# A change to a kernel

A Trainium2 kernel in Tile. Each change is traced through the code before it is run; then its result is given, and at the end why.

## The inputs

From the reference program:

~~~python
D_MODEL = 2048
BATCH = 1
SEQ = 256
DEPTH = 2
NSA_HEADS = 8
NSA_KV_HEADS = 2
NSA_HEAD_DIM = 64
NSA_GROUP = NSA_HEADS // NSA_KV_HEADS
NSA_WIDTH = NSA_HEADS * NSA_HEAD_DIM
NSA_KV_WIDTH = NSA_KV_HEADS * NSA_HEAD_DIM
CMP_LEN = 32
CMP_STRIDE = 16
CMP_HIDDEN = 256
SLC_BLOCK = 64
SLC_TOPK = 16
WINDOW = 512
Q_BLOCK = 128
ROPE_THETA = 500000.0
ROPE_DIMS = NSA_HEAD_DIM // 4
S5_WIDTH = 512
S5_GROUP_CH = 16
S5_GROUPS = S5_WIDTH // S5_GROUP_CH
S5_STATE = 64
GDN_HEADS = 8
GDN_HEAD_DIM = 128
GDN_WIDTH = GDN_HEADS * GDN_HEAD_DIM
GDN_CONV = 4
GDN_CHUNK = 64
MIX_WIDTH = NSA_WIDTH + S5_WIDTH + GDN_WIDTH
D_FF = 5504
FFN_CONV = 3
EPS = 1e-6
NEG_BIG = -1e30
IN_SPLITS = (NSA_WIDTH,) + (NSA_KV_WIDTH,) * 6 + (3 * NSA_HEADS, S5_WIDTH, 3 * GDN_WIDTH, GDN_WIDTH, GDN_HEADS, GDN_HEADS)
IN_COLS = sum(IN_SPLITS)
kernel_name = 'hymba_nsa_s5_gdn_convffn'
~~~

The reference program's inputs, by name, type and shape:

~~~text
x: float32 [1, 256, 2048]
attn_norm: float32 [2, 2048]
w_in: float32 [2, 2048, 5928]
nsa_q_norm: float32 [2, 64]
nsa_kc_norm: float32 [2, 64]
nsa_ks_norm: float32 [2, 64]
nsa_kw_norm: float32 [2, 64]
cmp_pe: float32 [2, 32, 64]
cmp_k_w1: float32 [2, 32, 64, 256]
cmp_k_w2: float32 [2, 256, 64]
cmp_v_w1: float32 [2, 32, 64, 256]
cmp_v_w2: float32 [2, 256, 64]
nsa_out_norm: float32 [2, 512]
s5_lam_re: float32 [2, 32, 64]
s5_lam_im: float32 [2, 32, 64]
s5_log_dt: float32 [2, 32]
s5_b_re: float32 [2, 32, 64, 16]
s5_b_im: float32 [2, 32, 64, 16]
s5_c_re: float32 [2, 32, 16, 64]
s5_c_im: float32 [2, 32, 16, 64]
s5_d: float32 [2, 512]
s5_w_glu: float32 [2, 512, 512]
s5_out_norm: float32 [2, 512]
gdn_conv: float32 [2, 4, 3072]
gdn_a_log: float32 [2, 8]
gdn_dt_bias: float32 [2, 8]
gdn_norm: float32 [2, 128]
w_out: float32 [2, 2048, 2048]
ffn_norm: float32 [2, 2048]
ffn_w_in: float32 [2, 2048, 11008]
ffn_conv: float32 [2, 3, 11008]
ffn_conv_b: float32 [2, 11008]
ffn_w_out: float32 [2, 5504, 2048]
~~~

## The kernel

This version passes the check below. Parts that the changes do not touch are left out, as marked.

~~~python
import numpy as np
import concourse.bass as bass
import concourse.tile as tile
from concourse import mybir
F32 = mybir.dt.float32
F32R = mybir.dt.float32r
BF16 = mybir.dt.bfloat16
AF = mybir.ActivationFunctionType
OP = mybir.AluOpType
AX = mybir.AxisListType
PSUM = bass.MemoryType.PSUM
DEPTH = 2
D = 2048
T = 256
KT = D // 128
FF = 5504
NF = FF // 128
EPS = 1e-6
# ... lines 19 to 24 left out
BASE = 16
LEVELS = (32, 64, 128)
C_Q, C_KC, C_VC, C_KS, C_VS, C_KW, C_VW = 0, 512, 640, 768, 896, 1024, 1152
C_NG, C_U, C_QKV, C_Z, C_A, C_B = 1280, 1304, 1816, 4888, 5912, 5920
def _cut(kts, n):
# ... lines 30 to 32 left out
    out, at = [], 0
    for i in range(m):
        w = q + (i < r)
        out.append(kts[at:at + w])
        at += w
    return out
def _gemm_parts(kts):
    return _cut(kts, 8)
def _weights():
# ... lines 42 to 62 stand in the diff
                u.append((("wo", o, c, i), len(p) * 128))
    for hf, fs in enumerate(HALVES):
        for f in fs:
            for s in "gu":
                for i, p in enumerate(_gemm_parts(range(KT))):
                    u.append((("f" + s, f, i), len(p) * 128))
        for c in range(16):
            for i, p in enumerate(_gemm_parts(fs)):
                u.append((("fo", hf, c, i), len(p) * 128))
    off, at = {}, 0
    for k, n in u:
        off[k] = (at, n)
        at += 128 * n
    return off, at
def _pack_weights(inp, l, off, total):
    out = np.empty(total, np.float32)
    def put(key, a):
        o, n = off[key]
        out[o:o + 128 * n].reshape(128, n)[...] = a.reshape(128, n)
    w = inp["w_in"][l].reshape(KT, 128, -1).transpose(1, 0, 2)
    xs = np.r_[C_VS:C_VS + 128, C_VW:C_VW + 128, C_NG:C_NG + 24, C_A:C_A + 8, C_B:C_B + 8]
    for i, (a, b) in enumerate(XS_KT):
        put(("xs", i), w[:, a:b, xs])
    heads = np.arange(64)
    def cols(key, idx, src, kts):
        for i, p in enumerate(_gemm_parts(kts)):
            put(key + (i,), src[:, p[0]:p[-1] + 1, idx])
    r = np.arange(128)
    for nm, c in (("kc", C_KC), ("vc", C_VC), ("ks", C_KS), ("kw", C_KW)):
# ... lines 92 to 111 left out
    for o, ks in enumerate(OUT_KT):
# ... lines 113 to 123 left out
def _place(items):
    off, at = {}, 0
# ... lines 126 to 209 left out
def _s5_mats(inp, l):
    out = np.zeros((4, 2, 64, 16, 2, 16), np.float32)
    for i, nm in enumerate(("b_re", "b_im", "c_re", "c_im")):
# ... lines 213 to 218 left out
class _K:
# ... lines 220 to 230 left out
    def tap(self, name, src):
        if name in self.taps:
# ... lines 233 to 245 stand in the diff
        nc.vector.tensor_scalar(t, ps[:, 0:2], scale, eps, OP.mult, OP.add)
        r = self.small([2], "ts_r")
# ... lines 248 to 254 stand in the diff
    def split_to(self, hi, lo, src):
        self.nc.scalar.activation(out=hi, in_=src, func=AF.Copy)
        self.nc.vector.tensor_tensor(lo, src, hi.bitcast(F32), OP.subtract)
    def load(self, key):
        o, n = self.woff[key]
        w = self.ap[f"w{self.l}"]
        raw = self.wp.tile([128, 1024], F32, name="raw", tag="raw", bufs=3)
        self.nc.sync.dma_start(raw[:, :n], bass.AP(tensor=w.tensor, offset=o, ap=[[n, 128], [1, n]]))
        return raw, n
    def weight(self, key):
        raw, n = self.load(key)
        hi = self.wp.tile([128, 1024], F32R, name="whi", tag="whi")
        lo = self.wp.tile([128, 1024], F32R, name="wlo", tag="wlo")
        self.split_to(hi[:, :n], lo[:, :n], raw[:, :n])
        return hi, lo
    def product(self, key, kts, xh, xl):
        ps = self.psg.tile([128, 512], F32, name="gps", tag="g")[:, 0:256]
        parts = _gemm_parts(kts)
        n, i = len(list(kts)), 0
        for j, part in enumerate(parts):
            hi, lo = self.weight(key + (j,))
            for m, k in enumerate(part):
                h, o = hi[:, 128 * m:128 * m + 128], lo[:, 128 * m:128 * m + 128]
                self.mm(ps, h, xh[k], start=(i == 0), stop=False)
                self.mm(ps, h, xl[k], start=False, stop=False)
# ... lines 280 to 288 stand in the diff
                for t in range(2):
                    s = slice(128 * t, 128 * t + 128)
# ... lines 291 to 296 stand in the diff
        xh, xl = [], []
        for k in range(KT):
            h = self.xp.tile([128, T], F32R, name="xh", tag="xh")
            o = self.xp.tile([128, T], F32R, name="xl", tag="xl")
            nc.scalar.activation(out=h, in_=self.x[k], func=AF.Identity, scale=self.p(gain, k))
            nc.vector.scalar_tensor_tensor(o, self.x[k], self.p(gain, k), h.bitcast(F32), OP.mult, OP.subtract)
            xh.append(h)
            xl.append(o)
        return xh, xl
    def squares(self):
        return self.xp.tile([128, T], F32, name="acc", tag="acc", bufs=1)
    def add_square(self, acc, k):
        nc = self.nc
        if k == 0:
            nc.gpsimd.tensor_tensor(acc, self.x[0], self.x[0], OP.mult)
            return
# ... lines 313 to 318 stand in the diff
        R = self.xp.tile([128, T], F32, name="R", tag="R", bufs=1)
        self.nc.scalar.activation(out=R, in_=ps[:, 0:256], func=AF.Copy)
        return t, r, R
    def conv(self, ps, R, tap, n, bias, pool, name):
# ... lines 323 to 326 left out
        if bias is None:
            nc.scalar.activation(out=a, in_=p, func=AF.Identity, scale=tap(n - 1))
        else:
            nc.scalar.activation(out=a, in_=p, func=AF.Identity, scale=tap(n - 1), bias=bias)
# ... lines 331 to 333 left out
    def ffn(self, last):
        nc, tc = self.nc, self.tc
        xh, xl = self.xparts("fn")
        _, _, R = self.norm(self.acc)
        with tc.tile_pool(name="ffn", bufs=2, reuse_waits="tile") as fp, \
                tc.tile_pool(name="ffg", bufs=23, reuse_waits="tile") as gp:
            for hf, fs in enumerate(HALVES):
                gh, gl = {}, {}
                for f in fs:
                    out = []
                    for s, j in (("g", f), ("u", NF + f)):
                        ps = self.product(("f" + s, f), range(KT), xh, xl)
# ... lines 346 to 361 left out
    def out_proj(self, o, xh, xl):
        nc = self.nc
        if o:
            self.acc = self.squares()
        for c in range(16):
            ps = self.product(("wo", o, c), OUT_KT[o], xh, xl)
            nc.vector.tensor_tensor(self.x[c], ps, self.x[c], OP.add)
            if o:
                self.add_square(self.acc, c)
    def later(self, *fs):
        self.queue.extend(fs)
    def step(self, n=1):
        for _ in range(min(n, len(self.queue))):
            self.queue.pop(0)()
    def pool(self, name, bufs, side="left", **k):
        p = self.tc.tile_pool(name=name, bufs=bufs, side=side, reuse_waits="tile", **k)
# ... lines 378 to 380 left out
    def mixers(self, xh, xl, kept):
        nc, tc = self.nc, self.tc
        mx = self.mx
        self.queue = []
        self.er, self.r, self.R = self.norm(self.acc)
        self.og = mx.tile([128, 2, 1024], F32, name="og")
# ... lines 387 to 391 left out
        self.zr = mx.tile([128, 2], F32, name="zr")
# ... lines 393 to 409 stand in the diff
                self.step(per)
# ... lines 411 to 416 stand in the diff
        raw = {}
        for nm in ("kc", "vc", "ks", "kw"):
            ps = self.product((nm,), range(KT), xh, xl)
            raw[nm] = self.ns.tile([128, T], F32, name="nraw", tag="nraw", bufs=3)
# ... lines 421 to 439 stand in the diff
        for k in OUT_KT[0]:
            mh[k], ml[k] = part("xh"), part("xl")
# ... lines 442 to 448 stand in the diff
                                        self.og[:, a, 128 * (h + e):128 * (h + e) + 128], self.c("ident"))
            for e in range(2):
                self.split_to(mh[8 + h + e], ml[8 + h + e], pt[:, 256 * e:256 * e + 256])
        self.out_proj(0, mh, ml)
        for g in OUT_KT[1]:
            mh[g], ml[g] = part("xh"), part("xl")
# ... lines 455 to 459 left out
        self.tap("og", self.og)
        self.close(nsa)
    def small_columns(self, ps):
        nc = self.nc
        lg = self.small([2, 40], "lg")
        for a in range(2):
            r = self.r[:, a:a + 1]
            nc.scalar.activation(out=self.vns[:, a, :], in_=ps[a][:, 0:256], func=AF.Identity, scale=r)
            nc.vector.tensor_scalar(lg[:, a, :], ps[a][:, 256:296], r, None, OP.mult)
        th = self.small([2, 24], "th")
        nc.scalar.activation(out=th, in_=lg[:, :, 0:24], func=AF.Tanh, scale=0.5)
        nc.vector.tensor_scalar(self.gates, th, 0.5, 0.5, OP.mult, OP.add)
        tb = self.small([2, 8], "tb")
        nc.scalar.activation(out=tb, in_=lg[:, :, 32:40], func=AF.Tanh, scale=0.5)
# ... lines 474 to 498 left out
    def windows(self, nm, raw):
        nc = self.nc
        t2 = self.ns.tile([128, 2, T], F32, name="t2" + nm)
        for kv in range(2):
            src = raw[64 * kv:64 * kv + 64, :]
            nc.gpsimd.dma_start(t2[0:64, kv, 0:240], src[:, 0:240])
            nc.gpsimd.dma_start(t2[64:128, kv, 0:240], src[:, 16:256])
            nc.vector.tensor_copy(t2[:, kv, 240:256], self.p("pe"))
# ... lines 507 to 513 stand in the diff
                w, _ = self.load(("w1" + s, q))
                for i in range(4):
                    ii = 4 * q + i
                    self.mm(hp[0:32, 256 * j:256 * j + 256], t2[:, :, ii], w[:, 256 * i:256 * i + 256],
                            start=(ii == 0), stop=(ii == 15))
# ... lines 519 to 535 stand in the diff
                            start=(f == 0), stop=(f == 1))
            self.vcm = self.ns.tile([128, 128], F32, name="vcm")
            nc.vector.tensor_scalar(self.vcm[0:15, :], vp[0:15, 0:128], 0.5, None, OP.mult)
            kc = self.ns.tile([128, 16], F32, name="kcm")
# ... lines 540 to 557 stand in the diff
            nc.vector.tensor_tensor(self.kcm[:, 0:15], kc[:, 0:15], sq[:, 0:15], OP.add)
    def gelu2(self, out, src, pool, name, shape):
# ... lines 560 to 563 left out
        nc.scalar.activation(out=a, in_=src, func=AF.Square)
        nc.vector.tensor_scalar(a, a, 0.044715, 1.0, OP.mult, OP.add)
        nc.vector.tensor_tensor(a, a, x, OP.mult)
        nc.scalar.activation(out=a, in_=a, func=AF.Tanh, scale=float(np.sqrt(2.0 / np.pi)))
        flat = out if len(out.shape) == 2 else out.rearrange("p a b -> p (a b)")
        nc.vector.scalar_tensor_tensor(flat, a, 1.0, x, OP.add, OP.mult)
# ... lines 570 to 576 stand in the diff
            nc.vector.tensor_tensor(t, rp.rearrange("p (a t) -> p a t", a=2), bc(self.c("rs")), OP.mult)
            nc.gpsimd.tensor_tensor(x[:, j:j + 2, :], x[:, j:j + 2, :], bc(self.c("rc")), OP.mult)
            nc.vector.tensor_tensor(x[:, j:j + 2, :], x[:, j:j + 2, :], t, OP.add)
# ... lines 580 to 586 stand in the diff
            for a in range(2):
                self.mm(st[:, 4 * j + 2 * a:4 * j + 2 * a + 2], sq[:, 128 * a:128 * a + 128], self.c("blk2"))
        f = self.ns.tile([128, 2, 2, 2], F32, name="kf")
# ... lines 590 to 596 stand in the diff
                for kv in range(2):
                    self.mm(fp[64 * kv:64 * kv + 64, o:o + 128], f[:, j, a, kv:kv + 1].to_broadcast([128, 64]),
                            self.c("ident"))
        for j, (k, g) in enumerate(((ks, "gks"), (kw, "gkw"))):
            nc.vector.scalar_tensor_tensor(kk[:, j, :], k, self.p(g), fp[:, 256 * j:256 * j + 256], OP.mult, OP.mult)
        self.rope(kk, 2, self.ns)
# ... lines 603 to 606 left out
    def nsa_query(self, g, ps):
        nc = self.nc
# ... lines 609 to 615 stand in the diff
    def nsa_attend(self):
# ... lines 617 to 622 left out
        for a in range(2):
            v = lambda t: t[:, a].rearrange("p g k -> p (g k)")
# ... lines 625 to 631 stand in the diff
                for g in range(4):
                    self.mm(cs[kv][:, a, g, 0:15], self.qr[r, g, 128 * a:128 * a + 128], self.kcm[r, 0:15])
        pc = ns.tile([128, 2, 8, 15], F32, name="pc")
        for a in range(2):
# ... lines 636 to 639 left out
            for kv in range(2):
                nc.vector.tensor_tensor(w[:, 4 * kv:4 * kv + 4], cs[kv][:, a, :, 0:15],
                                        sc[:, a, :, kv:kv + 1].to_broadcast([128, 4, 15]), OP.mult)
            nc.vector.tensor_tensor(w, w, msk("cadd"), OP.add)
            m = self.small([8], "cm")
            nc.vector.tensor_reduce(m, w, AX.X, OP.max)
# ... lines 646 to 648 left out
            nc.vector.tensor_reduce(m, w, AX.X, OP.add)
# ... lines 650 to 656 left out
        for a in range(2):
            nk = 128 * (a + 1)
# ... lines 659 to 665 stand in the diff
                nc.scalar.activation(out=t[0:15, :], in_=ct[0:15, :], func=AF.Copy)
                cts.append(t)
            for r, t in zip(halves, cts):
                self.mm(O[r, :], self.vcm[0:15, r], t[0:15, :], start=True, stop=False)
# ... lines 670 to 676 stand in the diff
                            self.mnegb.rearrange("p (o k) -> p o k", o=1).to_broadcast([128, 2, 128]),
# ... lines 678 to 680 left out
                    nc.vector.tensor_reduce(mx, s, AX.X, OP.max)
                    nc.vector.tensor_scalar(mx, mx, scal, -1.0, OP.mult, OP.mult)
                    p = ns.tile([128, 2, T], F32, name="pp", tag="pp", bufs=8)
                    ls = self.small([2], "ls")
                    for b in range(2):
                        nc.scalar.activation(out=p[:, b, 0:nk], in_=s[:, b, :], func=AF.Exp, scale=scal,
# ... lines 687 to 693 left out
            for b in range(2):
# ... lines 695 to 701 stand in the diff
                        t = ns.tile([128, 512], F32, name="pt", tag="pt", bufs=3)
                        if kv:
                            nc.vector.tensor_copy(t, tp)
                        else:
                            nc.scalar.activation(out=t, in_=tp, func=AF.Copy)
                        pts.append(t)
                    for kv, r in enumerate(halves):
                        self.mm(O[r, :], self.vns[:, kt, 128 * b + 64 * kv:128 * b + 64 * kv + 64], pts[kv],
                                start=False, stop=(b == 1 and kt == a))
            sq = ns.tile([128, 512], F32, name="osq", tag="rt", bufs=2)
# ... lines 712 to 723 stand in the diff
            for g in range(4):
# ... lines 725 to 731 stand in the diff
        b_re, b_im = self.s5t(), self.s5t()
        self.cm = s5.tile([128, 2, 16, 32], F32, name="cm")
        nc.scalar.dma_start(b_re, src[:, 0])
        nc.scalar.dma_start(b_im, src[:, 1])
        nc.scalar.dma_start(self.cm, src[:, 2:4])
        c_im = self.cm[:, 1]
        b_re, b_im = [t.rearrange("p (q h) -> p q h", q=16) for t in (b_re, b_im)]
        st = lambda n: self.sm.tile([128, 16], F32, name="s5" + n, tag="s5" + n, bufs=1)
        tt, ts, stt = nc.vector.tensor_tensor, nc.vector.tensor_scalar, nc.vector.scalar_tensor_tensor
        lre, lim = self.p("lre"), self.p("lim")
        dt, mag, th = st("dt"), st("mag"), st("th")
# ... lines 743 to 746 left out
        k = st("k")
# ... lines 748 to 753 left out
        sn, cs, t = st("sn"), st("cs"), st("t")
        nc.scalar.activation(out=sn, in_=th, func=AF.Sin)
        nc.scalar.activation(out=t, in_=th, func=AF.Sin, scale=0.5)
        tt(t, t, t, OP.mult)
        ts(cs, t, -2.0, 1.0, OP.mult, OP.add)
        br, bi, den, nr, cr, ci = st("br"), st("bi"), st("den"), st("nr"), st("cr"), st("ci")
# ... lines 760 to 786 left out
        for j in range(2):
            pt = self.mps()
# ... lines 789 to 794 left out
        pw = [(st("pc0"), st("ps0")), (st("pc1"), st("ps1"))]
        nc.vector.memset(tb[:, 0, :, 0:1], 1.0)
        nc.vector.memset(tb[:, 1, :, 0:1], 0.0)
        pc, pq = cs, sn
        n = 1
        t2 = st("t2")
        while n < SCAN:
# ... lines 802 to 821 left out
            pc, pq = nc_, ns_
# ... lines 823 to 843 stand in the diff
        pr = 4 * ct + q
        r = slice(32 * q, 32 * q + 32)
        bu = self.mps()
        for j in range(2):
            self.mm(bu[:, 256 * j:256 * j + 256], self.bt[r, j, ct, :], self.uT[r, ct, :])
# ... lines 849 to 856 left out
        W = s5.tile([128, 512], F32, name="tW", tag="tW", bufs=1)
        mg = self.mag[:, pr:pr + 1].to_broadcast([128, SCAN])
        ini = [0.0, 0.0]
        for c in range(NS):
# ... lines 861 to 863 left out
            if c < NS - 1:
# ... lines 865 to 869 left out
                nc.vector.scalar_tensor_tensor(e[:, 1:2], wr, pc, e[:, 0:1], OP.mult, OP.subtract)
# ... lines 871 to 886 stand in the diff
        nc.scalar.activation(out=a, in_=y, func=AF.Square)
        nc.vector.tensor_scalar(a, a, 0.044715, 1.0, OP.mult, OP.add)
        nc.vector.tensor_tensor(a, a, y, OP.mult)
        nc.scalar.activation(out=a, in_=a, func=AF.Tanh, scale=float(np.sqrt(2.0 / np.pi)))
        nc.vector.scalar_tensor_tensor(self.so[:, ct, :], a, 1.0, y, OP.add, OP.mult)
    def s5_finish(self):
        nc, s5 = self.nc, self.s5
        gh, gl, w = [], [], []
# ... lines 895 to 901 stand in the diff
                gl.append(o)
        def gate(ct):
            if ct == 0:
                w.extend(self.weight(("glu", i)) for i in range(2))
                st["acc"] = s5.tile([128, T], F32, name="s5acc")
            acc = st["acc"]
            ps = self.mps()[:, 0:256]
            for k in range(4):
                o = 512 * (k % 2) + 128 * ct
                hi, lo = w[k // 2][0][:, o:o + 128], w[k // 2][1][:, o:o + 128]
                self.mm(ps, hi, gh[k], start=(k == 0), stop=False)
                self.mm(ps, hi, gl[k], start=False, stop=False)
                self.mm(ps, lo, gh[k], start=False, stop=(k == 3))
            t = s5.tile([128, T], F32, name="s5t", tag="s5y")
            nc.scalar.activation(out=t, in_=ps, func=AF.Tanh, scale=0.25)
            y = self.so[:, ct, :]
            nc.vector.scalar_tensor_tensor(y, t, 1.0, y, OP.add, OP.mult)
            if ct == 0:
                nc.scalar.activation(out=acc, in_=y, func=AF.Square)
            else:
                q = s5.tile([128, T], F32, name="s5q", tag="s5a")
                nc.scalar.activation(out=q, in_=y, func=AF.Square)
                nc.gpsimd.tensor_tensor(acc, acc, q, OP.add)
        def norm():
            _, r = self.tokstat(st["acc"], 1.0 / 512, 16 * EPS)
            fp = self.spread(r)
            for ct in range(4):
                y = self.so[:, ct, :]
                nc.vector.scalar_tensor_tensor(y, y, self.p("gso", ct), fp[:, 0:256], OP.mult, OP.mult)
        self.later(parts, lambda: [gate(ct) for ct in range(4)], norm)
    def gdn_conv(self, h, j, ps):
# ... lines 933 to 935 left out
        nc.scalar.activation(out=t, in_=a, func=AF.Tanh, scale=0.5)
# ... lines 937 to 944 left out
    def gdn_head(self, h):
# ... lines 946 to 952 left out
        G = gd.tile([128, 384], F32, name="G", tag="G", bufs=1)
        mle, ones = self.c("mle"), self.c("ones")
# ... lines 955 to 961 stand in the diff
        E = gd.tile([128, 384], F32, name="E", tag="E", bufs=1)
        nc.scalar.activation(out=E, in_=df[:, 0:384], func=AF.Exp)
# ... lines 964 to 970 stand in the diff
        for a, p_ in enumerate((pa, pb)):
            j = gd.tile([128, 128], F32, name="junk", tag="junk", bufs=1)
# ... lines 973 to 982 left out
        nc.vector.scalar_tensor_tensor(nq[:, 0:512].rearrange("p (a i) -> p a i", a=2),
                                       pa.rearrange("p (a i) -> p a i", a=2), c[:, 0:1], eb(0, 256), OP.mult, OP.mult)
# ... lines 985 to 991 stand in the diff
            nc.scalar.activation(out=self.vb[:, e, a, :], in_=vp[:, 128 * a:128 * a + 128], func=AF.Identity,
# ... lines 993 to 999 stand in the diff
    def gdn_solve(self, h0):
# ... lines 1001 to 1003 left out
        diag = bass.AP(tensor=nq.tensor, offset=nq.offset, ap=[nq.ap[0], [768, 2], [512, 2], [1, 128]])
        v3 = lambda t: t.rearrange("p (e a i) -> p e a i", e=2, a=2)
        mk = lambda n: self.c(f"lv{n}").rearrange("p (a b i) -> p a b i", a=1, b=1).to_broadcast([128, 2, 2, 128])
        tl = lambda n: gd.tile([128, 512], F32, name=n, tag=n)
# ... lines 1008 to 1021 stand in the diff
            t = gd.tile([4 * nb, BASE, BASE], F32, name="bt", tag="bt", bufs=1)
# ... lines 1023 to 1068 stand in the diff
            self.mm(at(op, 2 * e + 1), nq[:, e, 640:768], w[:, e, 1, :], start=False, stop=True)
        f = self.small([4], "gf")
        for j in range(4):
            jk = gd.tile([128, 128], F32, name="junk", tag="junk", bufs=1)
            nc.scalar.activation(out=jk, in_=at(op, j), func=AF.Square, accum_out=f[:, j:j + 1])
        nc.vector.scalar_tensor_tensor(f, f, 1.0 / 128, fe.rearrange("p e a -> p (e a)"), OP.mult, OP.add)
        nc.gpsimd.tensor_tensor(f, f, self.c("mhalf")[:, 0:4], OP.pow)
# ... lines 1076 to 1084 stand in the diff
            zr = self.zr[:, a:a + 1]
# ... lines 1086 to 1095 stand in the diff
        with pool("const", 1) as cp, pool("par", 1) as self.pp, pool("w", 3) as self.wp, \
                pool("xp", 16) as xp, pool("xq", 2) as xq, pool("sm", 2) as self.sm, pool("mix", 1) as self.mx, \
# ... lines 1098 to 1104 stand in the diff
                if l == 0:
                    res, rp = self.pool("res", 1)
                    self.parm = self.params("parm")
                    self.residual(rp, kept)
                    self.cst = cp.tile([128, self.ap["cst"].shape[1]], F32, name="cst")
                    nc.scalar.dma_start(self.cst, self.ap["cst"])
                    self.identb = cp.tile([128, 128], BF16, name="identb")
# ... lines 1112 to 1126 stand in the diff
                if l == self.depth - 1:
                    for i in range(4):
                        nc.sync.dma_start(self.ap["y"][:, 4 * i:4 * i + 4, :], self.xt[:, 4 * i:4 * i + 4, :])
                else:
                    kept = dr.tile([128, KT, T], F32, name=f"kept{l}")
                    for i in range(4):
                        nc.scalar.dma_start(kept[:, 4 * i:4 * i + 4, :], self.xt[:, 4 * i:4 * i + 4, :])
# ... lines 1134 to 1137 left out
    def residual(self, pool, src):
        xt = pool.tile([128, KT, T], F32, name="xt")
# ... lines 1140 to 1146 stand in the diff
        self.nc.scalar.dma_start(t, a)
        return t
class _Two:
    def __init__(self, many, few):
        self.many, self.few = many, few
    def tile(self, shape, dt, name, tag, **k):
        return (self.many if tag in ("xh", "xl") else self.few).tile(shape, dt, name=name, tag=tag, **k)
def _arrays(inputs, depth=DEPTH):
# ... lines 1155 to 1157 left out
    arrays = {"x": np.ascontiguousarray(inp["x"][0].reshape(T, KT, 128).transpose(2, 1, 0)), "cst": cst}
# ... lines 1159 to 1165 left out
def kernel(**inputs):
# ... lines 1167 to 1171 left out
    ap["y"] = nc.dram_tensor("y", (128, KT, T), F32, kind="ExternalOutput").ap()
# ... lines 1173 to 1177 left out
~~~

## The check

Each version is built for the chip and then run in the instruction-level simulator with its race detector on. The run must end, and the outputs must be finite and agree with the reference within bounds. A version can fail by a data race, a semaphore race, a deadlock, NaN or inf, wrong values, a read of memory that it has not written, or a refusal by the build. The simulator fills memory that was never written with NaN and refuses most reads of bytes that still belong to an earlier tile. Tile gives a tile its slot at its first write; tiles of one tag take their slots in the order in which the code first writes them, while other ready work may be reordered; a deadlock over slots is found when the kernel is built.

## Change 1, to the kernel above

~~~diff
--- before.py
+++ after.py
@@ -42,21 +42,29 @@
     u = []
     for i, (a, b) in enumerate(XS_KT):
         u.append((("xs", i), (b - a) * 296))
-    cols = [("u", i) for i in range(4)]
-    for h in range(8):
-        cols += [("gq", h), ("gk", h), ("gv", h)]
-    cols += [("kc",), ("vc",), ("ks",), ("kw",)] + [("q", g) for g in range(4)]
-    for c in cols:
-        for i, p in enumerate(_gemm_parts(range(KT))):
-            u.append((c + (i,), len(p) * 128))
+    def cols(*keys):
+        for c in keys:
+            for i, p in enumerate(_gemm_parts(range(KT))):
+                u.append((c + (i,), len(p) * 128))
+    def head(h):
+        cols(("gq", h), ("gk", h), ("gv", h))
+    cols(*[("u", i) for i in range(4)])
+    for c in range(2):
+        head(2 * c)
+        head(2 * c + 1)
+        for i in range(8):
+            u.append((("z", c, i), 2 * 512))
+    head(4)
+    head(5)
+    for i in range(2):
+        u.append((("glu", i), 2 * 512))
+    cols(("kc",), ("vc",), ("ks",), ("kw",))
+    head(6)
     for s in "kv":
         for i in range(4):
             u.append((("w1" + s, i), 4 * 256))
-    for i in range(2):
-        u.append((("glu", i), 2 * 512))
-    for c in range(2):
-        for i in range(8):
-            u.append((("z", c, i), 2 * 512))
+    head(7)
+    cols(*[("q", g) for g in range(4)])
     for o, ks in enumerate(OUT_KT):
         for c in range(16):
             for i, p in enumerate(_gemm_parts(ks)):
@@ -233,13 +241,13 @@
             self.nc.sync.dma_start(self.taps[name], src)
     def mm(self, out, lhsT, rhs, start=True, stop=True):
         self.nc.tensor.matmul(out, lhsT, rhs, start=start, stop=stop)
-    def mps(self):
-        return self.psm.tile([128, 512], F32, name="mps", tag="m")
+    def mps(self, tag="m"):
+        return self.psm.tile([128, 512], F32, name="mps" + tag, tag=tag, bufs=1 if tag == "m" else 2)
     def small(self, shape, name):
         return self.sm.tile([128] + shape, F32, name=name, tag=name)
     def tokstat(self, acc, scale, eps):
         nc = self.nc
-        ps = self.mps()
+        ps = self.mps("h")
         for a in range(2):
             self.mm(ps[:, a:a + 1], acc[:, 128 * a:128 * a + 128], self.c("ones")[:, 0:1])
         t = self.small([2], "ts_t")
@@ -248,7 +256,7 @@
         nc.gpsimd.tensor_tensor(r, t, self.c("mhalf")[:, 0:2], OP.pow)
         return t, r
     def spread(self, r):
-        ps = self.mps()
+        ps = self.mps("h")
         for a in range(2):
             self.mm(ps[:, 128 * a:128 * a + 128], r[:, a:a + 1].to_broadcast([128, 128]), self.c("ident"))
         return ps
@@ -280,9 +288,9 @@
                 self.mm(ps, o, xh[k], start=False, stop=(i == n - 1))
                 i += 1
         return ps
-    def product_tok(self, units, xh, xl, n):
+    def product_tok(self, units, xh, xl, n, after=lambda i: None):
         ps = [self.psg.tile([128, 512], F32, name="gps", tag="g")[:, 0:n] for _ in range(2)]
-        for key, a, b in units:
+        for i, (key, a, b) in enumerate(units):
             hi, lo = self.weight(key)
             for k in range(a, b):
                 h, o = hi[:, (k - a) * n:(k - a + 1) * n], lo[:, (k - a) * n:(k - a + 1) * n]
@@ -291,6 +299,7 @@
                     self.mm(ps[t], xh[k][:, s], h, start=(k == 0), stop=False)
                     self.mm(ps[t], xh[k][:, s], o, start=False, stop=False)
                     self.mm(ps[t], xl[k][:, s], h, start=False, stop=(k == KT - 1))
+            after(i)
         return ps
     def xparts(self, gain):
         nc = self.nc
@@ -313,6 +322,20 @@
         s = self.xp.tile([128, T], F32, name="sq", tag="sq", bufs=1)
         nc.gpsimd.tensor_tensor(s, self.x[k], self.x[k], OP.mult)
         nc.gpsimd.tensor_tensor(acc, acc, s, OP.add)
+    def first_squares(self, pool):
+        nc = self.nc
+        q = pool.tile([128, KT // 4, 4 * T], F32, name="q4")
+        for i in range(4):
+            nc.scalar.activation(out=q[:, i], in_=self.xt[:, 4 * i:4 * i + 4, :].rearrange("p k t -> p (k t)"),
+                                 func=AF.Square)
+        add = lambda o, a, b: nc.vector.tensor_tensor(o, a, b, OP.add)
+        add(q[:, 0], q[:, 0], q[:, 1])
+        add(q[:, 2], q[:, 2], q[:, 3])
+        add(q[:, 0], q[:, 0], q[:, 2])
+        add(q[:, 0, 0:512], q[:, 0, 0:512], q[:, 0, 512:1024])
+        acc = self.squares()
+        add(acc, q[:, 0, 0:256], q[:, 0, 256:512])
+        return acc
     def norm(self, acc):
         t, r = self.tokstat(acc, 1.0 / D, EPS)
         ps = self.spread(r)
@@ -393,17 +416,18 @@
         gdn, self.gd = self.pool("gdn", 2)
         s5, self.s5 = self.pool("s5", 1, "right")
         nc.vector.tensor_scalar(self.zr, self.r, 0.5, None, OP.mult)
-        self.s5_tables()
         ps = self.product_tok([(("xs", i), a, b) for i, (a, b) in enumerate(XS_KT)], xh, xl, 296)
         self.small_columns(ps)
+        self.uT = self.s5.tile([128, 4, T], F32, name="uT")
         for i in range(4):
             ps = self.product(("u", i), range(KT), xh, xl)
             nc.vector.tensor_tensor(self.uT[:, i, :], ps, self.R, OP.mult)
+        self.s5_tables()
         for i in range(4):
             self.s5_tile(i)
         self.s5_finish()
-        per = -(-len(self.queue) // 22)
-        for h in range(8):
+        per = -(-len(self.queue) // 24)
+        def head(h):
             for j, nm in enumerate(("gq", "gk", "gv")):
                 ps = self.product((nm, h), range(KT), xh, xl)
                 self.gdn_conv(h, j, ps)
@@ -411,6 +435,18 @@
             self.gdn_head(h)
             if h % 2:
                 self.gdn_solve(h - 1)
+        def gate(c):
+            ps = self.product_tok([(("z", c, i), 2 * i, 2 * i + 2) for i in range(8)], xh, xl, 512,
+                                  lambda i: self.step(per if i % 2 else 0))
+            self.gdn_gate(c, ps)
+        head(0)
+        head(1)
+        gate(0)
+        head(2)
+        head(3)
+        gate(1)
+        head(4)
+        head(5)
         self.step(len(self.queue))
         self.close(s5)
         nsa, self.ns = self.pool("nsa", 1, "right")
@@ -421,19 +457,18 @@
             nc.vector.tensor_tensor(raw[nm], ps, self.R, OP.mult)
             if nm in ("kc", "vc"):
                 self.windows(nm, raw[nm])
+        self.nsa_keys(raw["ks"], raw["kw"])
+        head(6)
         self.compress()
-        self.nsa_keys(raw["ks"], raw["kw"])
+        head(7)
         self.nsa_queries_begin()
         for g in range(4):
             ps = self.product(("q", g), range(KT), xh, xl)
             self.nsa_query(g, ps)
         self.nsa_attend()
-        for c in range(2):
-            ps = self.product_tok([(("z", c, i), 2 * i, 2 * i + 2) for i in range(8)], xh, xl, 512)
-            self.gdn_out(c, ps)
         self.close(gdn)
         self.res, rp = self.pool("res", 1)
-        self.xt = self.residual(rp, kept)
+        self.residual(rp, kept)
         self.parf = self.params("parf")
         part = lambda t: self.xp.tile([128, T], F32R, name=t, tag=t)
         mh, ml = {}, {}
@@ -442,7 +477,7 @@
         for k in range(4):
             self.split_to(mh[4 + k], ml[4 + k], self.so[:, k, :])
         for h in range(0, 8, 2):
-            pt = self.mps()
+            pt = self.mps("h")
             for e in range(2):
                 for a in range(2):
                     nc.tensor.transpose(pt[:, 256 * e + 128 * a:256 * e + 128 * a + 128],
@@ -507,7 +542,7 @@
         setattr(self, "t2" + nm, t2)
     def compress(self):
         nc, tc = self.nc, self.tc
-        hp = self.mps()
+        hp = self.mps("h")
         for j, s in enumerate("kv"):
             t2 = getattr(self, "t2" + s + "c").rearrange("p k (n i) -> p (k n) i", i=16)
             for q in range(4):
@@ -519,17 +554,17 @@
         if True:
             hs = self.ns.tile([128, 512], F32, name="hs", tag="rt", bufs=2)[0:32]
             nc.scalar.activation(out=hs, in_=hp[0:32, :], func=AF.Copy)
-            ht = self.mps()
+            ht = self.mps("h")
             for j in range(4):
                 self.mm(ht[:, 32 * j:32 * j + 32], hs[:, 128 * j:128 * j + 128], self.c("sel")[0:32, :])
             g = self.ns.tile([128, 4, 32], F32, name="cg")
             self.gelu2(g, ht[:, 0:128], self.ns, "cg", [128, 128])
-            kp = self.mps()
+            kp = self.mps("h")
             for kv in range(2):
                 for f in range(2):
                     self.mm(kp[64 * kv:64 * kv + 64, 0:15], self.p("w2k", 64 * f, 64), g[:, f, 16 * kv:16 * kv + 15],
                             start=(f == 0), stop=(f == 1))
-            vp = self.mps()
+            vp = self.mps("h")
             for kv in range(2):
                 for f in range(2):
                     self.mm(vp[0:15, 64 * kv:64 * kv + 64], g[:, 2 + f, 16 * kv:16 * kv + 15], self.p("w2v", 64 * f, 64),
@@ -540,18 +575,18 @@
             sq = self.ns.tile([128, 16], F32, name="kcsq")
             nc.scalar.activation(out=kc[:, 0:15], in_=kp[:, 0:15], func=AF.Copy, scale=0.5)
             nc.scalar.activation(out=sq[:, 0:15], in_=kp[:, 0:15], func=AF.Square, scale=0.5)
-            sp = self.mps()
+            sp = self.mps("h")
             self.mm(sp[0:15, 0:2], sq[:, 0:15], self.c("blk2"))
             f = self.ns.tile([128, 2], F32, name="kcf")
             nc.vector.tensor_scalar(f[0:15], sp[0:15, 0:2], EPS, None, OP.add)
             nc.gpsimd.tensor_tensor(f[0:15], f[0:15], self.c("mhalf")[0:15, 0:2], OP.pow)
-            fp = self.mps()
+            fp = self.mps("h")
             for kv in range(2):
                 self.mm(fp[64 * kv:64 * kv + 64, 0:15], f[0:15, kv:kv + 1].to_broadcast([15, 64]),
                         self.c("ident")[0:15, 0:15])
             nc.vector.scalar_tensor_tensor(kc[:, 0:15], kc[:, 0:15], self.p("gkc"), fp[:, 0:15], OP.mult, OP.mult)
             self.kcm = self.ns.tile([128, 16], F32, name="kcr")
-            rp = self.mps()
+            rp = self.mps("h")
             self.mm(rp[:, 0:15], self.c("perm"), kc[:, 0:15])
             nc.vector.tensor_tensor(sq[:, 0:15], rp[:, 0:15], self.c("kcs")[:, 0:15], OP.mult)
             nc.vector.tensor_tensor(kc[:, 0:15], kc[:, 0:15], self.c("kcc")[:, 0:15], OP.mult)
@@ -570,7 +605,7 @@
     def rope(self, x, n, pool):
         nc = self.nc
         for j in range(0, n, 2):
-            rp = self.mps()
+            rp = self.mps("h")
             self.mm(rp, self.c("perm"), x[:, j:j + 2, :].rearrange("p a t -> p (a t)"))
             t = pool.tile([128, 2, T], F32, name="rt", tag="rt", bufs=2)
             bc = lambda a: a.rearrange("p (o t) -> p o t", o=1).to_broadcast([128, 2, T])
@@ -580,7 +615,7 @@
     def nsa_keys(self, ks, kw):
         nc = self.nc
         self.kk = kk = self.ns.tile([128, 2, T], F32, name="kk")
-        st = self.mps()
+        st = self.mps("h")
         for j, k in enumerate((ks, kw)):
             sq = self.ns.tile([128, T], F32, name="ksq", tag="qsq", bufs=2)
             nc.scalar.activation(out=sq, in_=k, func=AF.Square)
@@ -590,7 +625,7 @@
         ff = f.rearrange("p j a k -> p (j a k)")
         nc.vector.tensor_scalar(ff, st[:, 0:8], EPS, None, OP.add)
         nc.gpsimd.tensor_tensor(ff, ff, self.c("mhalf")[:, 0:8], OP.pow)
-        fp = self.mps()
+        fp = self.mps("h")
         for j in range(2):
             for a in range(2):
                 o = 256 * j + 128 * a
@@ -609,7 +644,7 @@
         sq = self.ns.tile([128, T], F32, name="qsq", tag="qsq", bufs=2)
         nc.scalar.activation(out=sq, in_=ps, func=AF.Square)
         nc.scalar.activation(out=self.qg[:, g, :], in_=ps, func=AF.Identity, scale=self.p("gq"))
-        st = self.mps()
+        st = self.mps("h")
         for a in range(2):
             self.mm(st[:, 2 * a:2 * a + 2], sq[:, 128 * a:128 * a + 128], self.c("blk2"))
         nc.vector.tensor_copy(self.qst[:, :, g, :], st[:, 0:4].rearrange("p (a k) -> p a k", a=2))
@@ -625,7 +660,7 @@
             nc.vector.tensor_scalar(v(sc), v(self.qst), eq[:, a:a + 1], None, OP.add)
         nc.gpsimd.tensor_tensor(q16(sc), q16(sc), self.c("mhalf"), OP.pow)
         nc.vector.tensor_scalar(q16(sc), q16(sc), 0.125, None, OP.mult)
-        cs = [self.mps()[:, 0:128].rearrange("p (a g n) -> p a g n", a=2, g=4) for _ in range(2)]
+        cs = [self.mps("h")[:, 0:128].rearrange("p (a g n) -> p a g n", a=2, g=4) for _ in range(2)]
         for kv in range(2):
             r = slice(64 * kv, 64 * kv + 64)
             for a in range(2):
@@ -659,7 +694,7 @@
             O = self.mps()
             cts = []
             for kv in range(2):
-                ct = self.mps()
+                ct = self.mps("s")
                 for g in range(4):
                     nc.tensor.transpose(ct[0:15, 128 * g:128 * g + 128], pc[:, a, 4 * kv + g, :], self.c("ident"))
                 t = ns.tile([128, 512], F32, name="pt", tag="pt", bufs=3)
@@ -670,7 +705,7 @@
             P = []
             for kv, r in enumerate(halves):
                 for g in range(4):
-                    sp = self.mps()
+                    sp = self.mps("h")
                     s = sp[:, 0:2 * nk].rearrange("p (b k) -> p b k", b=2)
                     self.mm(s, self.qr[r, g, 128 * a:128 * a + 128], self.kk[r, :, 0:nk], start=True, stop=False)
                     self.mm(s[:, :, 128 * a:128 * a + 128], self.identb,
@@ -695,7 +730,7 @@
                 for kt in range(a + 1):
                     pts = []
                     for kv in range(2):
-                        tp = self.mps()
+                        tp = self.mps("s")
                         for g in range(4):
                             nc.tensor.transpose(tp[:, 128 * g:128 * g + 128],
                                                 P[4 * kv + g][:, b, 128 * kt:128 * kt + 128], self.c("ident"))
@@ -712,12 +747,12 @@
             nc.scalar.activation(out=sq, in_=O, func=AF.Square)
             nc.vector.tensor_tensor(sq[:, 0:256], sq[:, 0:256], sq[:, 256:512], OP.add)
             nc.vector.tensor_tensor(sq[:, 0:128], sq[:, 0:128], sq[:, 128:256], OP.add)
-            st = self.mps()
+            st = self.mps("s")
             self.mm(st[:, 0:1], sq[:, 0:128], self.c("ones")[:, 0:1])
             f = self.small([1], "of")
             nc.vector.tensor_scalar(f, st[:, 0:1], 1.0 / 512, EPS, OP.mult, OP.add)
             nc.gpsimd.tensor_tensor(f, f, self.c("mhalf")[:, 0:1], OP.pow)
-            fp = self.mps()
+            fp = self.mps("s")
             self.mm(fp[:, 0:128], f.to_broadcast([128, 128]), self.c("ident"))
             fs = ns.tile([128, 128], F32, name="ofs", tag="ofs", bufs=2)
             nc.scalar.activation(out=fs, in_=fp[:, 0:128], func=AF.Copy)
@@ -725,7 +760,7 @@
                 nc.vector.scalar_tensor_tensor(self.no[:, g, 128 * a:128 * a + 128], O[:, 128 * g:128 * g + 128],
                                                self.p("gno", g), fs, OP.mult, OP.mult)
     def s5t(self, dt=F32):
-        return self.s5.tile([128, 512], dt, name="s5tmp", tag="s5tmp", bufs=5)
+        return self.s5.tile([128, 512], dt, name="s5tmp", tag="s5tmp", bufs=4)
     def s5_tables(self):
         nc, s5 = self.nc, self.s5
         src = self.ap[f"s5m{self.l}"].rearrange("p m (q h) -> p m q h", q=16)
@@ -823,21 +858,11 @@
             pw.reverse()
             n *= 2
         self.tb, self.pend = tb, (pc, pq)
-        self.uT = s5.tile([128, 4, T], F32, name="uT")
     def s5_tile(self, ct):
-        xs, yp = {}, {}
+        xs = {}
         for q in range(4):
             self.later(lambda q=q: xs.__setitem__(q, self.s5_pair(ct, q)))
-            if q % 2:
-                self.later(lambda q=q: self.s5_sum(ct, q - 1, xs, yp))
-        self.later(lambda: self.s5_out(ct, yp))
-    def s5_sum(self, ct, q0, xs, ys):
-        yp = ys.setdefault(0, None) or self.mps()
-        ys[0] = yp
-        for j in range(2):
-            for q in (q0, q0 + 1):
-                self.mm(yp[32 * q:32 * q + 32, 0:256], self.cm[:, j, 4 * ct + q, :], xs[q][:, 256 * j:256 * j + 256],
-                        start=(j == 0), stop=(j == 1))
+        self.later(lambda: self.s5_out(ct, xs))
     def s5_pair(self, ct, q):
         nc, s5 = self.nc, self.s5
         sh = [128, 2, NS, SCAN]
@@ -871,16 +896,20 @@
                 nc.vector.tensor_tensor(e[:, 2:3], wi, pc, OP.mult)
                 nc.vector.scalar_tensor_tensor(e[:, 3:4], wr, pq, e[:, 2:3], OP.mult, OP.add)
                 ini = [e[:, 1:2], e[:, 3:4]]
-        X = s5.tile([128, 512], F32, name="tX", tag="tX", bufs=4)
+        X = s5.tile([128, 512], F32, name="tX", tag="tX", bufs=5)
         B = self.s5t()
         nc.gpsimd.tensor_tensor(v(X), v(W), cb, OP.mult)
         nc.gpsimd.tensor_tensor(v(B), v(W), sb, OP.mult)
         nc.gpsimd.tensor_tensor(X[:, 0:256], X[:, 0:256], B[:, 256:512], OP.subtract)
         nc.gpsimd.tensor_tensor(X[:, 256:512], X[:, 256:512], B[:, 0:256], OP.add)
         return X
-    def s5_out(self, ct, ys):
+    def s5_out(self, ct, xs):
         nc, s5 = self.nc, self.s5
-        yp = ys[0]
+        yp = self.mps()
+        for j in range(2):
+            for q in range(4):
+                self.mm(yp[32 * q:32 * q + 32, 0:256], self.cm[:, j, 4 * ct + q, :], xs[q][:, 256 * j:256 * j + 256],
+                        start=(j == 0), stop=(j == 1))
         y = s5.tile([128, T], F32, name="s5y", tag="s5y")
         nc.vector.scalar_tensor_tensor(y, self.uT[:, ct, :], self.p("sd", ct), yp[:, 0:256], OP.mult, OP.add)
         a = s5.tile([128, T], F32, name="s5a", tag="s5a")
@@ -895,7 +924,7 @@
         st = {}
         def parts():
             for ct in range(4):
-                ho = s5.tile([128, 512], F32R, name="tX", tag="tX", bufs=4)
+                ho = s5.tile([128, 512], F32R, name="tX", tag="tX", bufs=5)
                 h, o = ho[:, 0:256], ho[:, 256:512]
                 self.split_to(h, o, self.so[:, ct, :])
                 gh.append(h)
@@ -955,7 +984,7 @@
         nc.vector.tensor_scalar(G[:, 0:128], mle, g1, None, OP.mult)
         nc.vector.tensor_scalar(G[:, 128:256], ones, g1, None, OP.mult)
         nc.vector.tensor_scalar(G[:, 256:384], mle, g2, None, OP.mult)
-        df = self.mps()
+        df = self.mps("h")
         self.mm(df[:, 0:256], self.c("mgt"), G[:, 0:256], start=True, stop=False)
         self.mm(df[:, 128:256], ones, G[:, 256:384], start=False, stop=True)
         self.mm(df[:, 256:384], self.c("mgt"), G[:, 256:384])
@@ -964,7 +993,7 @@
         Ev = bass.AP(tensor=E.tensor, offset=E.offset, ap=[E.ap[0], [256, 2], [1, 128]])
         nc.gpsimd.tensor_tensor(Ev, Ev, mle.rearrange("p (o i) -> p o i", o=1).to_broadcast([128, 2, 128]), OP.mult)
         kq = self.kq
-        pa, pb = self.mps(), self.mps()
+        pa, pb = self.mps("h"), self.mps("h")
         self.mm(pa, kq[:, 0, 0:128], kq.rearrange("p a t -> p (a t)"))
         self.mm(pb[:, 0:256].rearrange("p (a i) -> p a i", a=2), kq[:, 0, 128:256], kq[:, :, 128:256])
         S = self.small([2], "gS")
@@ -985,7 +1014,7 @@
         nc.vector.scalar_tensor_tensor(nq[:, 512:768].rearrange("p (a i) -> p a i", a=2),
                                        pb[:, 0:256].rearrange("p (a i) -> p a i", a=2), c[:, 1:2], eb(256, 384),
                                        OP.mult, OP.mult)
-        vp = self.mps()
+        vp = self.mps("h")
         for a in range(2):
             nc.tensor.transpose(vp[:, 128 * a:128 * a + 128], self.vt[:, 128 * a:128 * a + 128], self.c("ident"))
         for a in range(2):
@@ -993,7 +1022,7 @@
                                  scale=sk[:, a:a + 1])
         qs = gd.tile([128, T], F32, name="qs", tag="cvt")
         nc.scalar.activation(out=qs, in_=kq[:, 1, :], func=AF.Square)
-        sp = self.mps()
+        sp = self.mps("h")
         for a in range(2):
             self.mm(sp[:, a:a + 1], qs[:, 128 * a:128 * a + 128], ones[:, 0:1])
         nc.vector.tensor_scalar(self.fe[:, e, :], sp[:, 0:2], 512 * EPS, 4 * 512 * EPS * EPS, OP.mult, OP.add)
@@ -1008,14 +1037,15 @@
         at = lambda t, j: t[:, 128 * j:128 * j + 128]
         nb = 128 // BASE
         scr = self.scr[(h0 // 2) % 2]
+        pitch = 129 * 128
+        blocks = lambda d: bass.AP(tensor=d.tensor, offset=d.offset, ap=[[129 * BASE, 4 * nb], [128, BASE], [1, BASE]])
+        whole = lambda d, t, n: bass.AP(tensor=d.tensor, offset=d.offset + pitch * t,
+                                        ap=[[128, 128], [pitch, n], [1, 128]])
         for e in range(2):
-            nc.sync.dma_start(scr[0][2 * e:2 * e + 2].rearrange("a p i -> p a i"), diag[:, e])
-        blocks = lambda d, j: bass.AP(tensor=d.tensor, offset=d.offset + 128 * 128 * j,
-                                      ap=[[129 * BASE, nb], [128, BASE], [1, BASE]])
+            nc.sync.dma_start(whole(scr[0], 2 * e, 2), diag[:, e])
         bk = gd.tile([4 * nb, BASE, BASE], F32, name="bk", tag="bk")
         ub = gd.tile([4 * nb, BASE, BASE], F32, name="ub", tag="ub")
-        for j in range(4):
-            nc.sync.dma_start(bk[nb * j:nb * j + nb], blocks(scr[0], j))
+        nc.sync.dma_start(bk, blocks(scr[0]))
         nc.gpsimd.tensor_copy(ub, self.c("eyeb")[0:4 * nb].rearrange("p (r c) -> p r c", r=BASE))
         for j in range(BASE - 1):
             n, m = j + 1, BASE - 1 - j
@@ -1023,46 +1053,45 @@
             nc.gpsimd.tensor_tensor(t[:, 0:n, 0:m], ub[:, 0:n, j:j + 1].to_broadcast([4 * nb, n, m]),
                                     bk[:, j:j + 1, n:].to_broadcast([4 * nb, n, m]), OP.mult)
             nc.gpsimd.tensor_tensor(ub[:, 0:n, n:], ub[:, 0:n, n:], t[:, 0:n, 0:m], OP.subtract)
-        for j in range(4):
-            nc.sync.dma_start(blocks(scr[1], j), ub[nb * j:nb * j + nb])
+        nc.sync.dma_start(blocks(scr[1]), ub)
         U, Tm = tl("gU"), tl("gT")
-        nc.sync.dma_start(U.rearrange("p (t i) -> p t i", t=4), scr[1].rearrange("t p i -> p t i"))
-        tp = self.mps()
+        nc.sync.dma_start(U.rearrange("p (t i) -> p t i", t=4), whole(scr[1], 0, 4))
+        tp = self.mps("s")
         for j in range(4):
             nc.tensor.transpose(at(tp, j), at(U, j), ident)
         nc.scalar.activation(out=Tm, in_=tp, func=AF.Copy)
         for n in LEVELS:
             N = tl("gN")
             nc.gpsimd.tensor_tensor(v3(N), diag, mk(n), OP.mult)
-            pp = self.mps()
+            pp = self.mps("s")
             for j in range(4):
                 self.mm(at(pp, j), at(N, j), at(Tm, j))
             P = tl("gP")
             nc.scalar.activation(out=P, in_=pp, func=AF.Copy)
-            du = self.mps()
+            du = self.mps("s")
             for j in range(4):
                 self.mm(at(du, j), at(P, j), at(U, j))
             if n < 128:
-                dt = self.mps()
+                dt = self.mps("s")
                 for j in range(4):
                     self.mm(at(dt, j), at(U, j), at(P, j))
             nc.vector.tensor_tensor(U, U, du, OP.subtract)
             if n < 128:
                 nc.vector.tensor_tensor(Tm, Tm, dt, OP.subtract)
         w = gd.tile([128, 2, 2, 128], F32, name="gw", tag="gw", bufs=1)
-        wp = self.mps()
+        wp = self.mps("s")
         for e in range(2):
             self.mm(at(wp, e), at(U, 2 * e), vb[:, e, 0, :])
         nc.scalar.activation(out=w[:, :, 0, :], in_=wp[:, 0:256].rearrange("p (e d) -> p e d", e=2), func=AF.Copy)
-        xp = self.mps()
+        xp = self.mps("s")
         for e in range(2):
             self.mm(at(xp, e), nq[:, e, 128:256], w[:, e, 0, :])
         nc.vector.tensor_tensor(vb[:, :, 1, :], vb[:, :, 1, :], xp[:, 0:256].rearrange("p (e d) -> p e d", e=2), OP.subtract)
-        wp = self.mps()
+        wp = self.mps("s")
         for e in range(2):
             self.mm(at(wp, e), at(U, 2 * e + 1), vb[:, e, 1, :])
         nc.scalar.activation(out=w[:, :, 1, :], in_=wp[:, 0:256].rearrange("p (e d) -> p e d", e=2), func=AF.Copy)
-        op = self.mps()
+        op = self.mps("s")
         for e in range(2):
             self.mm(at(op, 2 * e), nq[:, e, 256:384], w[:, e, 0, :])
             self.mm(at(op, 2 * e + 1), nq[:, e, 384:512], w[:, e, 0, :], start=True, stop=False)
@@ -1076,9 +1105,9 @@
         for e in range(2):
             for a in range(2):
                 j = 2 * e + a
-                nc.scalar.activation(out=self.og[:, a, 128 * (h0 + e):128 * (h0 + e) + 128], in_=at(op, j),
-                                     func=AF.Identity, scale=f[:, j:j + 1])
-    def gdn_out(self, c, ps):
+                o = self.og[:, a, 128 * (h0 + e):128 * (h0 + e) + 128]
+                nc.vector.scalar_tensor_tensor(o, at(op, j), f[:, j:j + 1], o, OP.mult, OP.mult)
+    def gdn_gate(self, c, ps):
         nc, gd = self.nc, self.gd
         gn = self.p("gdnn").rearrange("p (o d) -> p o d", o=1).to_broadcast([128, 4, 128])
         for a in range(2):
@@ -1086,10 +1115,8 @@
             t = gd.tile([128, 512], F32, name="zt", tag="gw", bufs=1)
             nc.scalar.activation(out=t, in_=ps[a], func=AF.Tanh, scale=zr)
             nc.vector.scalar_tensor_tensor(t, t, 1.0, ps[a], OP.add, OP.mult)
-            v = t.rearrange("p (h d) -> p h d", h=4)
-            nc.vector.scalar_tensor_tensor(v, v, zr, gn, OP.mult, OP.mult)
-            o = self.og[:, a, 512 * c:512 * c + 512]
-            nc.vector.tensor_tensor(o, o, t, OP.mult)
+            nc.vector.scalar_tensor_tensor(self.og[:, a, 512 * c:512 * c + 512].rearrange("p (h d) -> p h d", h=4),
+                                           t.rearrange("p (h d) -> p h d", h=4), zr, gn, OP.mult, OP.mult)
     def run(self):
         nc, tc = self.nc, self.tc
         pool = lambda name, bufs, **k: tc.tile_pool(name=name, bufs=bufs, **k)
@@ -1098,7 +1125,7 @@
                 pool("dr", 1, space=bass.MemoryType.DRAM) as dr, \
                 pool("psg", 3, space=PSUM) as self.psg, pool("psm", 5, space=PSUM) as self.psm:
             self.xp = _Two(xp, xq)
-            self.scr = [[dr.tile([4, 128, 128], F32, name=f"scr{i}{j}") for j in range(2)] for i in range(2)]
+            self.scr = [[dr.tile([4, 129 * 128], F32, name=f"scr{i}{j}") for j in range(2)] for i in range(2)]
             kept = self.ap["x"]
             for l in range(self.depth):
                 self.l = l
@@ -1112,15 +1139,12 @@
                     self.mnegb = cp.tile([128, 128], BF16, name="mnegb")
                     nc.vector.tensor_copy(self.identb, self.c("ident"))
                     nc.vector.tensor_copy(self.mnegb, self.c("mneg"))
-                    self.acc = self.squares()
-                    for k in range(KT):
-                        self.add_square(self.acc, k)
+                    self.acc = self.first_squares(rp)
                     parts = self.xparts("an")
-                    zero = rp.tile([128, 512], F32, name="zero")
+                    zero = rp.tile([128, 516], F32, name="zero")
                     nc.gpsimd.memset(zero, 0.0)
                     for i in range(2):
-                        nc.scalar.dma_start(self.scr[i][1].rearrange("t p i -> p t i"),
-                                            zero.rearrange("p (t i) -> p t i", t=4))
+                        nc.scalar.dma_start(self.scr[i][1].rearrange("t (p i) -> (t p) i", i=516), zero)
                     self.close(res)
                 self.mixers(*parts, kept)
                 self.ffn(l == self.depth - 1)
@@ -1140,7 +1164,7 @@
         for i in range(4):
             self.nc.scalar.dma_start(xt[:, 4 * i:4 * i + 4, :], src[:, 4 * i:4 * i + 4, :])
         self.x = [xt[:, k, :] for k in range(KT)]
-        return xt
+        self.xt = xt
     def params(self, name):
         a = self.ap[f"{name}{self.l}"]
         t = self.pp.tile([128, a.shape[1]], F32, name=name, tag=name)
~~~

### Trace

1. Hunks, in order.
 - `_weights`: reorders the offsets in HBM. Keys and sizes stay the same.
 - `mps(tag)`: "m" gets 1 bank, "h" 2, "s" 2. `tokstat` and `spread` take "h".
 - `product_tok`: adds `after(i)`.
 - `first_squares`: tile `q4` [128,4,1024], ScalarE squares, VectorE sums. `self.xt` is now set in `residual`.
 - `mixers`: `uT` and `s5_tables` move, heads become calls, and `gate(0)`/`gate(1)` stand among the heads. `compress` moves after `head(6)`.
 - Compress, rope, keys, query, attend, head and solve: new `mps` tags.
 - `s5t` 5 to 4 slots, "tX" 4 to 5. `s5_sum` is folded into `s5_out`.
 - Solve: DRAM scratch pitch 129*128, with single block DMAs.
 - End of solve multiplies into `og`. `gdn_gate` now writes `og`.
 - `run`: `scr` shape, `zero` [128,516].

2. Weights. `load` looks up `self.woff[key]`, and `_pack_weights` puts by the same key, so order is only locality. The "z" unit is 2*512 = 1024 columns, which fits `raw` [128,1024]. The reordered key set is u, gq/gk/gv for 0 to 7, z, glu, kc/vc/ks/kw, w1k/w1v and q. Each appears once.

3. PSUM banks. `psg` has 3, and `psm` has 1 + 2 + 2 = 5. The total is 8, which is all the banks the Trainium skill's PSUM page gives.

4. Can slots deadlock? `gdn_head`: `df`, `pa`, `pb` on two "h" banks. `pb` needs `df` back, and its reader `E = Exp(df)` depends on nothing from `pb`. In compress, `hp`, `ht`, then `kp` needs `hp` back, read by `hs`. `vp` needs `ht` back, read by `gelu2`. `sp` needs `kp`, read by `kc` and `sq`. `fp` needs `vp`, read by `vcm`. In the solve levels, `pp`, `du`, `dt` on two "s" banks: `dt` needs `pp`, read by copy `P`. `U -= du` follows `dt`'s read of `U` and frees `du`. In attend, `O` sits alone in "m" while `ct`/`tp` use "s" and `sp` uses "h". The two `cs` hold "h" until their products are done, before `sp`. No cycle appears.

5. `s5_out`: `yp` gets start at j=0 and stop at j=1 for q=0..3, at partitions 32q. Each q is its own quadrant, and `first_mm` clears per bank and quadrant, so the interleaved groups stay apart. It needs four X tiles live, and "tX" has 5.

6. `s5t` with 4 slots. The allocations between `b_re, b_im` and the transposes, and those at the start of `s5_pair`, are left out, so the live count cannot be formed.

7. Queue count. Each tile gives 4 pairs + 1 out = 5, four tiles give 20, and `s5_finish` adds 3: total 23. `per = -(-23 // 24)` = 1. If the step at line 409 runs once per product, heads 0, 1 give 6, gate 0 gives 4 (odd i), heads 2, 3 give 6, gate 1 gives 4: 20 in all. The last three go in head 4. A leftover is drained by `self.step(len(self.queue))` before `close(s5)`. `glu` holds two of the three `whi`/`wlo` slots and no other weight is fetched inside that lambda.

8. `uT` is first written by the "u" products, under the name `self.uT` set just before. Its readers are the queued pairs. `s5_tables` no longer reassigns it.

9. `first_squares`: `q[:, i]` is [128,1024], and the source is 4 tiles of 256 flattened, so shapes agree. Sums run 4096 to 1024 to 512 to 256 columns, all written before being read. `self.xt` is set by `residual(rp, kept)` beforehand. `q4` costs 16 KiB per partition in the temporary `res` pool; the total for that phase cannot be formed from the printed lines.

10. Scratch. `pitch` = 16512 = 8 * 2064, and the block step `129*BASE` is 2064. Block 8t therefore starts at matrix t. The largest element is 31*2064 + 15*128 + 15 = 65919, below 4*16512 = 66048. Block b inside a matrix starts at 16b*128 + 16b, the diagonal. Zeroing: 16512/516 = 32 rows times 4 = 128 partitions, covering all of it. `whole(scr[0], 2e, 2)` lies inside for e = 1: 2*16512 + 16512 + 127*128 + 127 = 65919. Shapes [32,16,16] match `bk` and `ub`.

11. `og`: who writes it first? The solve for pair `h0` now ends with `nc.vector.scalar_tensor_tensor(o, at(op, j), f[:, j:j + 1], o, OP.mult, OP.mult)`, where `o` is `og[:, a, 128*(h0+e) : +128]`. It reads `og` as `in1`. Before, the solve only wrote `og` by an activation, and `gdn_out` multiplied afterwards. Operands are legal: one PSUM tensor, one SBUF tensor and a scalar.

12. First trips. `head(0)` does no solve. `head(1)`: `h % 2` is 1, so `gdn_solve(0)` is called and reads `og` columns 0:256 for a = 0 and 1. Only then comes `gate(0)`, whose `gdn_gate(0, ps)` writes columns 0:512.

13. Could the solve be deferred? The printed body issues its DMAs and matmuls directly, and the call is `self.gdn_solve(h - 1)` with no `self.later`. Could `og` be filled earlier? It is `mx.tile([128, 2, 1024], F32, name="og")`. Lines 387 to 391 are left out, but an initial value would not rescue it: `gate(0)` overwrites columns 0:256 with the plain gate, and heads 0 and 1 lose their result. Tile keeps program-order dependencies on `og`, so reordering cannot put the gate first.

14. Later trips. `gdn_solve(2)` in `head(3)` reads 256:512 after `gate(0)`, correct. `gate(1)` writes 512:1024 after `head(3)`, and solves 4 and 6 read 512:768 and 768:1024 after it, correct. Only pair 0 is wrong, in both layers.

15. Moved keys and compress: `raw["ks"]`, `raw["kw"]` are read by `nsa_keys` directly. "nraw" has 3 slots; the fourth tile waits for `kc`, whose readers in `windows` are already issued. `t2kc` and `t2vc` are single named tiles kept until `compress`.

16. Weighing. The certain fault is the order of `gdn_solve(0)` and `gate(0)`. In layer 0, the solve reads `og` bytes that no printed line has written, in a pool open from the start, and these hold the NaN fill. This is met before any output comparison. If the read were tolerated, heads 0 and 1 would come out as the gate alone, finite but wrong. The forecast is a read of unwritten memory, with NaN on the way or wrong values as the alternatives. The unseen `s5t` count is a smaller, undecided risk.

Verdict before the run: it reads memory that it has not written, or goes out of bounds (chance of passing: 3 in 100).

### Result

The version read memory that it had not written, or went out of bounds.

~~~text
RuntimeError: Attempt to read data for sbuf tensor og_196 (id: 49) accessed memory that's uninitialized
~~~

## Trying a fix

Steps 11 to 13 found this: the message's `og_196`, an SBUF tensor, is the tile `og`, read as `in1` when `head(1)` runs `gdn_solve(0)` ahead of `gate(0)`. Each gate must precede its first solve. Both gates move one head earlier, and `_weights` follows that order.

~~~diff
--- before.py
+++ after.py
@@ -52,7 +52,7 @@
     for c in range(2):
         head(2 * c)
-        head(2 * c + 1)
         for i in range(8):
             u.append((("z", c, i), 2 * 512))
+        head(2 * c + 1)
     head(4)
     head(5)
@@ -441,9 +441,9 @@
             self.gdn_gate(c, ps)
         head(0)
+        gate(0)
         head(1)
-        gate(0)
         head(2)
+        gate(1)
         head(3)
-        gate(1)
         head(4)
         head(5)
~~~

`gate(0)` now fills columns 0:512 before solves 0 and 2, and `gate(1)` fills 512:1024 before solves 4 and 6. The 20 queue steps through `head(3)` stay 20. The `zt` tile shares the one-slot tag "gw" with the solve's `w`, but neither is held across a call. What remains is a fault hidden until now, in the scratch pitch, the four `s5t` slots or the left-out lines; the build having gone through makes a slot deadlock unlikely. Chance of passing: 88 in 100.

The patched version passed the check.

The run confirms that solve 0 now finds its gate in `og`, in the simulator and not on a chip. The patch cures the fault and keeps the in-place multiply. Moving `gate(1)` and the "z" units in `_weights` is more than the fault needed, since solve 4 already followed `gate(1)`; neither hunk was tested alone. The count of 20 queue steps rests on the printed `self.step(per)`, which stands in the loop over a head's three products, and on the `after` calls of the gates.

## Why change 1 failed

The rule comes from the code: the solve now multiplies in place, so the gate of its columns must be written before it, and Tile keeps dependencies in the order of the code. In the starting kernel the solve only wrote `og` by an activation, and `gdn_out` multiplied later.

A chip would be harmed too (not run): the solve would scale leftover SBUF bytes, and `gate(0)` would then replace the result of heads 0 and 1 with the bare gate.

The trace in hindsight. The forecast was right. Steps 11 and 12 decided it: the new in-place operand, then the call order. Step 14's ranges recount correctly: solves 2, 4 and 6 each follow their gate. The queue total of 23 and the scratch maximum of 65919 below 66048 also hold. Two details were wrong without bearing on the verdict. Step 7 puts the heads' queue step at line 409 and leaves open whether it runs once per product, but it is line 410, printed as `self.step(per)` inside the loop over the three products. Step 8 names only the queued pairs as readers of `uT`, but `s5_out` reads it too, and it is queued later still. Step 6 and part of step 13 rested on left-out lines (`s5t` use, and whether `og` had an initial value). The message settles that bytes of `og` were read unwritten. The patched version keeps `bufs=4` for `s5t`, the new PSUM tags and the scratch layout, so these raise no failure in this check. Step 16's wrong values, had the read been tolerated, were not run; the overwrite they rest on is gone from the patched version.

To carry over. When a final multiply is turned into an in-place update of a buffer that another routine now fills, list each consumer call with its column range and check that the filling call precedes it, the first pair included.
